# A change to a kernel

A Trainium2 kernel in Tile. Each change is traced through the code before it is run; then its result is given, and at the end why.

## The inputs

From the reference program:

~~~python
D_MODEL = 1024
BATCH = 1
SEQ = 2048
DEPTH = 2
GRID_W = 64
D_GROUP = 256
N_GROUPS = 4
D_MIX = N_GROUPS * D_GROUP
HEAD_DIM = 64
CONV_A_WIDTH = 31
CONV_B_WIDTH = 3
SWA_Q_HEADS = D_GROUP // HEAD_DIM
SWA_KV_HEADS = 2
SWA_WINDOW = 128
SWA_BLOCK = 128
NA_HEADS = D_GROUP // HEAD_DIM
NA_KH_MAX = 8
NA_KW = 16
ROPE_THETA = 10000.0
EPS = 1e-6
NEG_INF = -1e30
SPLIT_SIZES = (
    D_GROUP, D_GROUP, D_GROUP,
    D_GROUP, D_GROUP, D_GROUP, D_GROUP,
    SWA_Q_HEADS * HEAD_DIM, SWA_KV_HEADS * HEAD_DIM,
    SWA_KV_HEADS * HEAD_DIM, D_GROUP,
    NA_HEADS * HEAD_DIM, NA_HEADS * HEAD_DIM,
    NA_HEADS * HEAD_DIM, D_GROUP,
)
D_IN = sum(SPLIT_SIZES)
kernel_name = "hymba_style_bidir_hybrid_encoder"
_drawn_inputs = setup_inputs
def setup_inputs(seed: int = 0) -> dict:
    key = jax.random.key(seed)
    ks = jax.random.split(key, 12)
    f32 = jnp.float32
    x = jax.random.normal(ks[0], (BATCH, SEQ, D_MODEL), f32)
    norm_g = 1.0 + 0.05 * jax.random.normal(ks[1], (DEPTH, D_MODEL), f32)
    w_in = jax.random.normal(ks[2], (DEPTH, D_MODEL, D_IN), f32) * D_MODEL ** -0.5
    w_out = jax.random.normal(ks[3], (DEPTH, D_MIX, D_MODEL), f32) * D_MIX ** -0.5
    conv_a_w = jax.random.normal(ks[4], (DEPTH, CONV_A_WIDTH, D_GROUP), f32) * CONV_A_WIDTH ** -0.5
    conv_a_b = 0.02 * jax.random.normal(ks[5], (DEPTH, D_GROUP), f32)
    ln_a_g = 1.0 + 0.05 * jax.random.normal(ks[6], (DEPTH, D_GROUP), f32)
    ln_a_b = 0.02 * jax.random.normal(ks[7], (DEPTH, D_GROUP), f32)
    conv_b_w = jax.random.normal(ks[8], (DEPTH, CONV_B_WIDTH, D_GROUP), f32) * CONV_B_WIDTH ** -0.5
    swa_sink = jax.random.normal(ks[9], (DEPTH, SWA_Q_HEADS), f32)
    na_rpb = 0.1 * jax.random.normal(ks[10], (DEPTH, NA_HEADS, 2 * NA_KH_MAX - 1, 2 * NA_KW - 1), f32)
    final_norm_g = 1.0 + 0.05 * jax.random.normal(ks[11], (D_MODEL,), f32)
    return {"x": x, "norm_g": norm_g, "w_in": w_in, "w_out": w_out,
            "conv_a_w": conv_a_w, "conv_a_b": conv_a_b, "ln_a_g": ln_a_g, "ln_a_b": ln_a_b,
            "conv_b_w": conv_b_w, "swa_sink": swa_sink, "na_rpb": na_rpb,
            "final_norm_g": final_norm_g}
def setup_inputs(seed=0):
    import zlib
    import numpy as np
    out = dict(_drawn_inputs(seed))
    spreads = {}
    factors = {'conv_a_b': 5.959, 'ln_a_g': 3.703, 'ln_a_b': 8.0, 'swa_sink': 8.0, 'na_rpb': 8.0}
    for name, (base, spread) in spreads.items():
        noise = np.random.default_rng([zlib.crc32(name.encode()), seed]).standard_normal(out[name].shape)
        drawn = base * np.exp(spread * noise) if base else spread * noise
        out[name] = __import__('jax').numpy.asarray(drawn.astype(out[name].dtype))
    for name, factor in factors.items():
        out[name] = (out[name] * factor).astype(out[name].dtype)
    return out
~~~

## The kernel

This version passes the check below. Parts that the changes do not touch are left out, as marked.

~~~python
from contextlib import ExitStack, contextmanager
import concourse.bass as bass
from concourse import mybir
from concourse.masks import make_identity
from concourse._compat import with_exitstack
F32 = mybir.dt.float32
I32 = mybir.dt.int32
F32R = mybir.dt.float32r
AF = mybir.ActivationFunctionType
ALU = mybir.AluOpType
PSUM = bass.MemoryType.PSUM
DRAM = bass.MemoryType.DRAM
DEPTH = 2
SEQ = 2048
DM = 1024
P = 128
KT = DM // P
CH = 512
NCH = SEQ // CH
NET = 28
EPS = 1e-6
BIG = 1e30
DROWS = [(0, 12), (4, 16), (12, 16), (20, 12)]
DCOLS = [(0, 24), (8, 32), (24, 32), (40, 24)]
ROW_M0 = [4, 0, 0, 0]
COL_M0 = [8, 0, 0, 0]
RPW = 47
RPR = 24
TYP = [0, 1, 1, 2]
def window(i, j):
    R, C = DROWS[i][1], DCOLS[j][1]
    return (15, 5, C) if (R, C) == (16, 24) else (R, 4, C)
def mask_layout():
    offs, tot = {}, 0
    for ti, i in enumerate((0, 1, 3)):
        for tj, j in enumerate((0, 1, 3)):
            n = window(i, j)[0] * DCOLS[j][1]
            offs[(ti, tj)] = (tot, n, i, j)
            tot += n
    return offs, tot
MOFF, MTOT = mask_layout()
PG, PAW, PBW, PAB, PLG, PLB = 0, 8, 70, 76, 78, 80
NPAR = 82
GW = 30 + CH + 15
TB, TH, XTB, GA, GB = 6, 2, 4, 4, 4
QSB, PRB, PTB = 2, 3, 2
GRP = 8
RU, RD = 3, 3
PF, UNITS, SPACING = 7, 4, 5
PF_LATE, UNITS_LATE, SPACING_LATE = 4, 5, 3
LEAD = 0.0
KSB, VTB, WB = 3, 3, 3
E_A_U, E_A_V, E_A_Z = 0, 2, 4
E_B_B, E_B_C, E_B_X, E_B_Z = 6, 8, 10, 12
E_C_Q, E_C_K, E_C_V, E_C_Z = 14, 16, 17, 18
E_D_Q, E_D_K, E_D_V, E_D_Z = 20, 22, 24, 26
@with_exitstack
def trunk(ctx, tc, xT, w_in, w_out, par, sink, rpb, fg, trig, cmask, dmask, out):
    nc = tc.nc
    pe, act, dve, pool, sp = nc.tensor, nc.scalar, nc.vector, nc.gpsimd, nc.sync
    def mkpool(name, bufs=1, **kw):
        return ctx.enter_context(tc.tile_pool(name=name, bufs=bufs, **kw))
    const = mkpool("const")
    slot = mkpool("slot")
    wp = mkpool("wp")
    gp = mkpool("gp")
    ap_ = mkpool("attn")
    dr = mkpool("dr", space=DRAM)
    ps = mkpool("ps", space=PSUM)
    uid = [0]
    def T(pool_, shape, dt, tag, bufs, name=None):
        uid[0] += 1
        return pool_.tile(shape, dt, tag=tag, bufs=bufs, name=f"{name or tag}_{uid[0]}")
    def f(ap):
        return ap.bitcast(F32)
    @contextmanager
    def prio(d):
        tc.cur_priority += d
        yield
        tc.cur_priority -= d
    def cs(c):
        return slice(c * CH, (c + 1) * CH)
    def xrows(src, k, c):
        return src[2 * k * P:(2 * k + 2) * P, cs(c)].rearrange("(k p) t -> p k t", p=P)
    from collections import deque
    clk = {"pe": 0.0, "dve": 0.0}
    class Counted:
        def __init__(self, eng):
            self.eng = eng
        def __getattr__(self, name):
            fn = getattr(self.eng, name)
            def call(*a, **kw):
                out = kw.get("out")
                n = 1
                if out is not None:
                    for step in out.ap[1:]:
                        n *= step[1]
                clk["dve"] = max(clk["dve"], clk["pe"] - 1.0) + 0.12 + n * 1.15e-3
                return fn(*a, **kw)
            return call
    dve = Counted(dve)
    def mm(out, lhsT, rhs, start, stop, cost):
        pe.matmul(out=out, lhsT=lhsT, rhs=rhs, start=start, stop=stop)
        clk["pe"] += cost
    par_t = [const.tile([P, NPAR], F32, name=f"par{l}") for l in range(DEPTH)]
    ident = const.tile([P, P], F32, name="ident")
    ones = const.tile([P, P], F32, name="ones")
    cm = const.tile([P, 3 * P], F32, name="cm")
    fg_t = const.tile([P, KT], F32, name="fg_t")
    RC = [const.tile([P, 4 * NCH], F32, name=f"rc{l}") for l in range(DEPTH + 1)]
    def dram(name, shape, dt=F32):
        return dr.tile(shape, dt, name=name)
    LP = []
    for l in range(DEPTH):
        L = {"par": par_t[l]}
        L["aw"] = L["par"][:, PAW:PAW + 62]
        L["bw"] = L["par"][:, PBW:PBW + 6]
        for nm, w in (("lbh", 2), ("lbq", 2), ("sink", 4), ("nsink", 4)):
            L[nm] = const.tile([P, w], F32, name=f"{nm}{l}")
        L["KD"] = [dram(f"KD{l}_{p}", [2, P, SEQ]) for p in range(2)]
        L["QD"] = [dram(f"QD{l}_{p}", [2, 64, SEQ // P, 2 * P]) for p in range(2)]
        L["KC"] = [dram(f"KC{l}", [2, P, SEQ])]
        L["QC"] = [dram(f"QC{l}_{p}", [2, 64, SEQ // P, 2 * P]) for p in range(2)]
        L["VC"] = dram(f"VC{l}", [P, 2, SEQ // P, P])
        L["VD"] = [dram(f"VD{l}_{p}", [64, 32, 2 * P]) for p in range(2)]
        L["G"] = [dram(f"G{l}_{e}", [P, SEQ]) for e in range(8)]
        L["Y"] = [dram(f"Y{l}_{e}", [P, 2, SEQ]) for e in range(4)]
        L["X"] = dram(f"X{l}", [DM, SEQ])
        L["rep"] = dram(f"rep{l}", [P, 4 * RPR * RPW])
        L["bias"] = dram(f"bias{l}", [4, P, MTOT])
        LP.append(L)
    evs, bg, units, taps = [], [], [], deque()
    waiting, done = deque(), set()
    gap = [0]
    pace = {"spacing": SPACING, "units": UNITS, "pf": PF}
    def advance(lst):
        for g in list(lst):
            if next(g, "end") == "end":
                lst.remove(g)
    def point():
        advance(evs)
        advance(units)
        gap[0] += 1
        if waiting and gap[0] >= pace["spacing"] and len(units) < pace["units"] and waiting[0][0]() :
            gap[0] = 0
            g = waiting.popleft()[1]()
            units.append(g)
            next(g)
        advance(bg)
        while taps and clk["dve"] < clk["pe"] + LEAD:
            if next(taps[0], "end") == "end":
                taps.popleft()
    def idle_until(cond):
        n = 0
        while not cond():
            point()
            clk["pe"] += 1.8
            n += 1
            assert n < 4000, "nothing more happens"
    def hold(n):
        for _ in range(n):
            yield
    def split(src, hi, lo, eng=None):
        act.copy(out=hi, in_=src)
        (eng or dve).tensor_tensor(out=lo, in0=src, in1=f(hi), op=ALU.subtract)
    def pairs(pool_, dt, tag, nb, n=4):
        ts = [T(pool_, [P, 2, CH], dt, tag, nb) for _ in range(n)]
        return [t[:, i] for t in ts for i in range(2)]
    def new_slot(s):
        return (pairs(slot, F32R, f"s{s}h", 4), pairs(slot, F32R, f"s{s}l", 4))
    def whole(v, k):
        a = v[k]
        return bass.AP(tensor=a.tensor, offset=a.offset, ap=[a.ap[0], [CH, 2], [1, CH]])
# ... lines 174 to 187 left out
    def col_sums(ps_, x, n):
        for b in range(0, n, P):
            m = min(P, n - b)
            mm(ps_[:m, b // P:b // P + 1], x[:, b:b + m], ones[:, 0:1], True, True, 0.1)
    def spread(r, n):
        rb = T(ps, [P, CH], F32, "s", 2, "rb")
        for b in range(0, n, P):
            m = min(P, n - b)
            mm(rb[:, b:b + m], r[:m, b // P:b // P + 1].broadcast_to([m, P]), ident[:m, :m], True, True, 0.12)
        return rb
    def rstd_steps(l, c, acc, key):
        pt = T(ps, [P, CH], F32, "s", 2, "cs")
        col_sums(pt, acc, CH)
        yield
        rsqrt_cols(RC[l][:, 4 * c:4 * c + 4], pt[:, 0:4], DM)
        done.add(key)
    def load_x(l, c, split_rows=False):
        src = xT if l == 0 else LP[l - 1]["X"]
        xts = []
        for k in range(KT // 2):
            t = T(gp, [P, 2, CH], F32, "xt", XTB)
            sp.dma_start(out=t, in_=xrows(src, k, c))
            xts += [t[:, 0], t[:, 1]]
        return xts
    def stat_steps(c, xts):
        acc = T(gp, [P, CH], F32, "t", TB, "acc")
        for k in range(KT):
            if k == 0:
                act.activation(out=acc, in_=xts[k], func=AF.Square)
            else:
                sq = T(gp, [P, CH], F32, "t", TB, "sq")
                act.activation(out=sq, in_=xts[k], func=AF.Square)
                (dve if c == 0 else pool).tensor_tensor(out=acc, in0=acc, in1=sq, op=ALU.add)
            if k % 2:
                yield
        yield from rstd_steps(0, c, acc, ("rc", 0, c))
    def stat_stream(c):
        xts = load_x(0, c)
        yield from hold(8)
        yield from stat_steps(c, xts)
    staged = {}
    def scale_steps(l, c, xts, per=2):
        rb = spread(RC[l][:, 4 * c:4 * c + 4], CH)
        yield
        rs = T(gp, [P, CH], F32, "t", TB, "rs")
        act.copy(out=rs, in_=rb)
        yield
        for k in range(KT):
            dve.scalar_tensor_tensor(out=xts[k], in0=xts[k], scalar=LP[l]["par"][:, PG + k:PG + k + 1], in1=rs,
                                     op0=ALU.mult, op1=ALU.mult)
            if k % per == per - 1:
                yield
        staged[(l, c)] = xts
    def stage_steps(l, c):
        while ("rc", l, c) not in done:
            yield
        xts = load_x(l, c)
        yield from hold(3)
        yield from scale_steps(l, c, xts)
    acts = {}
    def place_steps(l, c, s):
        while (l, c) not in staged:
            yield
        xts = staged.pop((l, c))
        hi, lo = new_slot(s)
        for k in range(KT):
            split(xts[k], hi[k], lo[k], pool if k % 2 else dve)
            if k % 2:
                yield
        acts[(l, c)] = (hi, lo)
    def place_y_steps(l, c, s):
        hi, lo = new_slot(s)
        for e in range(0, KT, 2):
            sp.dma_start(out=whole([f(x) for x in lo], e), in_=LP[l]["Y"][e // 2][:, :, cs(c)])
        yield from hold(2)
        for e in range(KT):
            split(f(lo[e]), hi[e], lo[e], pool if e % 2 else dve)
            if e % 2:
                yield
        acts[("y", l, c)] = (hi, lo)
    def put_k(dst, c, hl):
        sp.dma_start(out=dst[:, :, cs(c)].rearrange("s r t -> r s t"), in_=f(hl))
    def put_q(dst, c, hl):
        sp.dma_start(out=dst[:, :, 4 * c:4 * c + 4].rearrange("h r b x -> (h r) b x"),
                     in_=f(hl).rearrange("p b s q -> p b (s q)"))
    def ev_dk(l, p, c, pt):
        hl = T(gp, [P, 2, CH], F32R, "t2", TH)
        split(pt, hl[:, 0], hl[:, 1])
        yield
        put_k(LP[l]["KD"][p], c, hl)
    def ev_dq(l, p, c, pt):
        hl = T(gp, [P, 4, 2, P], F32R, "t2", TH)
        t = hl[:, :, 1]
        act.activation(out=f(t).rearrange("p j (a b) -> p a j b", a=8), func=AF.Copy, scale=-0.125,
                       in_=pt.rearrange("p (a j b) -> p a j b", j=4, a=8))
        split(f(t), hl[:, :, 0], t)
        yield
        put_q(LP[l]["QD"][p], c, hl)
    trigs = {}
    def load_trig(c):
        trigs[c] = T(gp, [P, 2, CH], F32, "xt", XTB, "trig")
        sp.dma_start(out=trigs[c], in_=trig[:, :, cs(c)])
    def ev_rope(l, kind, p, c, pt):
        sc = -0.125 if kind == "q" else 1.0
        hl = T(gp, [P, 4, 2, P], F32R, "t2", TH, "rhl")
        s0, s1 = (hl[:, :, 0], hl[:, :, 1]) if kind == "q" else (hl[:, 0:2], hl[:, 2:4])
        if kind == "k":
            s0, s1 = (x.rearrange("p a b t -> p (a b) t") for x in (s0, s1))
        raw, sw = f(s0), f(s1)
# ... lines 297 to 307 left out
        yield
        if kind == "q":
            put_q(LP[l]["QC"][p], c, hl)
        else:
            put_k(LP[l]["KC"][0], c, hl.rearrange("p (s a) b t -> p s (a b t)", s=2))
    def turned(pt):
        vt = T(gp, [P, CH], F32, "t", TB, "vt")
        act.copy(out=vt, in_=pt)
        yield
        tp = T(ps, [P, CH], F32, "pt", 2, "tv")
        for b in range(4):
            pe.transpose(out=tp[:, b * P:(b + 1) * P], in_=vt[:, b * P:(b + 1) * P], identity=ident)
        yield
        return tp
    def ev_vc(l, c, pt):
        tp = yield from turned(pt)
        hv = T(gp, [P, 8 * P], F32R, "t2", TH, "hv")
        hvv = hv.rearrange("t (g b s e) -> t b g s e", g=2, s=2, e=64)
        split(tp.rearrange("t (b g e) -> t b g e", g=2, e=64), hvv[:, :, :, 0, :], hvv[:, :, :, 1, :])
        yield
        sp.dma_start(out=LP[l]["VC"][:, :, 4 * c:4 * c + 4].rearrange("t g b x -> t g (b x)"),
                     in_=f(hv).rearrange("t (g y) -> t g y", g=2))
    def ev_vd(l, p, c, pt):
        tp = yield from turned(pt)
        hv = T(gp, [P, 4, 2, 2, 64], F32R, "t2", TH, "hv")
        split(tp.rearrange("t (b h e) -> t b h e", h=2, e=64), hv[:, :, :, 0, :], hv[:, :, :, 1, :])
        yield
        dst = LP[l]["VD"][p][:, 8 * c:8 * c + 8].rearrange("w (b a) x -> a w b x", a=2)
        for a in range(2):
            sp.dma_start(out=dst[a], in_=f(hv)[64 * a:64 * a + 64].rearrange("t b h s e -> t b (h s e)"))
    def tanh_half(pt):
        th = T(gp, [P, CH], F32, "t", TB, "th")
        act.activation(out=th, in_=pt, func=AF.Tanh, scale=0.5)
        return th
    def gate(pt):
        th = tanh_half(pt)
        g2 = T(gp, [P, CH], F32, "t", TB, "g2")
        dve.scalar_tensor_tensor(out=g2, in0=th, scalar=1.0, in1=pt, op0=ALU.add, op1=ALU.mult)
        return g2
    def ev_z(l, e, c, pt):
        g2 = gate(pt)
        yield
        sp.dma_start(out=LP[l]["G"][e][:, cs(c)], in_=g2)
    held, accs, gprev = {}, {}, {}
    def ev_av(l, e, c, pt):
        held[("th", e, c)] = tanh_half(pt)
        yield
    def ev_au(l, e, c, pt):
        L = LP[l]
        g = T(gp, [P, GW], F32, "gA", GA)
        if c == 0:
            dve.memset(g[:, 0:30], 0.0)
        else:
            dve.tensor_copy(out=g[:, 0:30], in_=gprev[(l, e)])
        if c == NCH - 1:
            dve.memset(g[:, 30 + CH:], 0.0)
        dve.scalar_tensor_tensor(out=g[:, 30:30 + CH], in0=held.pop(("th", e, c)), scalar=1.0, in1=pt,
                                 op0=ALU.add, op1=ALU.mult)
        if c < NCH - 1:
            gp_ = T(gp, [P, 30], F32, f"gp{e}", 2)
            dve.tensor_copy(out=gp_, in_=g[:, CH:CH + 30])
            gprev[(l, e)] = gp_
        taps.append(tap_steps(l, e, c, g))
        yield
    def tap_steps(l, e, c, g):
        L = LP[l]
# ... lines 374 to 379 left out
        for k in range(1, 31):
            dve.scalar_tensor_tensor(out=a[:, :n], in0=g[:, k:k + n], scalar=w[:, e * 31 + k:e * 31 + k + 1],
                                     in1=a[:, :n], op0=ALU.mult, op1=ALU.add)
            yield
        accs[(l, e, c)] = a
        if (l, 0, c) in accs and (l, 1, c) in accs:
            bg.append(ln_steps(l, c))
    def ln_steps(l, c):
        while ("az", l, c) not in done:
            yield
        a = [accs.pop((l, e, c)) for e in range(2)]
        yield from conv_ln(l, c * CH - 15, CH, [x[:, :CH] for x in a])
        if c == NCH - 1:
            yield from conv_ln(l, SEQ - 15, 15, [x[:, CH:CH + 15] for x in a])
        done.add(("yA", l, c))
    def conv_ln(l, t0, n, a):
        L = LP[l]
        s = T(gp, [P, CH], F32, "t", TB, "lns")
        pool.tensor_tensor(out=s[:, :n], in0=a[0], in1=a[1], op=ALU.add)
        yield
# ... lines 400 to 405 left out
        yield
        s2 = T(gp, [P, CH], F32, "t", TB, "lns2")
        s3 = s
        act.activation(out=s2[:, :n], in_=a[0], func=AF.Square)
# ... lines 410 to 423 left out
        rb = spread(r, n)
        yield
        for e in range(2):
            dve.scalar_tensor_tensor(out=a[e], in0=a[e], scalar=L["par"][:, PLG + e:PLG + e + 1], in1=rb[:, :n],
                                     op0=ALU.mult, op1=ALU.mult)
        yield
        v0 = max(0, -t0)
        for e in range(2):
            g2 = T(gp, [P, CH], F32, "t", TB, "ga")
            sp.dma_start(out=g2[:, v0:n], in_=L["G"][e][:, t0 + v0:t0 + n])
            th = s2
            act.activation(out=th[:, :n], in_=a[e], func=AF.Tanh, scale=0.5, bias=L["lbh"][:, e:e + 1])
            tb = T(gp, [P, CH], F32, "t", TB, "lntb")
            act.activation(out=tb[:, :n], in_=a[e], func=AF.Identity, bias=L["lbq"][:, e:e + 1], scale=0.25)
            yield
            dve.scalar_tensor_tensor(out=tb[:, :n], in0=th[:, :n], scalar=1.0, in1=tb[:, :n], op0=ALU.add, op1=ALU.mult)
            yield
            pool.tensor_tensor(out=tb[:, v0:n], in0=tb[:, v0:n], in1=g2[:, v0:n], op=ALU.mult)
            yield
            yield
            sp.dma_start(out=L["Y"][0][:, e, t0 + v0:t0 + n], in_=tb[:, v0:n])
    bprev = {}
    def ev_bc(l, e, c, pt):
        t = T(gp, [P, CH], F32, "t", TB, "bc")
        act.copy(out=t, in_=pt)
        held[("bc", e, c)] = t
        yield
    def ev_bx(l, e, c, pt):
        cx = T(gp, [P, CH + 3], F32, "gB", GB, "cx")
        if c == 0:
            dve.memset(cx[:, 0:2], 0.0)
# ... lines 455 to 465 left out
    def ev_bz(l, e, c, pt):
        held[("bz", e, c)] = gate(pt)
        yield
    def ev_bb(l, e, c, pt):
        L = LP[l]
        bgt = T(gp, [P, CH + 3], F32, "gB", GB, "bg")
        if c == 0:
            dve.memset(bgt[:, 0:1], 0.0)
# ... lines 474 to 482 left out
        w = L["bw"]
        a = T(gp, [P, CH + 3], F32, "gB", GB, "accB")
        dve.tensor_scalar(out=a[:, :n], in0=cx[:, 0:n], scalar1=w[:, e * 3:e * 3 + 1], scalar2=None, op0=ALU.mult)
        for k in (1, 2):
# ... lines 487 to 493 left out
        sp.dma_start(out=L["Y"][1][:, e, t0 + v0:t0 + n], in_=a[:, v0:n])
        yield
        done.add(("yB", l, e, c))
    def softmax(S, t, add, mn, sm, init):
        dve.tensor_tensor_reduce(out=t, in0=S, in1=add, scale=1.0, scalar=init,
                                 op0=ALU.add, op1=ALU.min, accum_out=mn)
    def load_q(q, c, b):
        qs = T(ap_, [P, 4, P], F32R, "qs", QSB)
        for d in range(2):
            sp.dma_start(out=f(qs)[64 * d:64 * d + 64].rearrange("r (h s) t -> r h (s t)", h=2),
                         in_=q[:, :, 4 * c + b].rearrange("h r x -> r h x"))
        return qs
    ctxs = {}
    def ctx_d(l, i, p):
        L = LP[l]
        r0, nr = DROWS[i]
        ks = []
        for hh in range(2):
            k = T(ap_, [P, 2 * CH], F32, "ks", KSB).bitcast(F32R)
            sp.dma_start(out=f(k)[:, :nr * 64], in_=L["KD"][p][:, 64 * hh:64 * hh + 64, r0 * 64:(r0 + nr) * 64])
            ks.append(k)
        g = T(ap_, [P, CH], F32, "ag", 2)
        sp.dma_start(out=g, in_=L["G"][6 + p][:, cs(i)])
        return ks, g
    def ctx_c(l, c, g):
        L = LP[l]
        b0, b1 = max(0, 4 * c - 1), min(SEQ // P, 4 * c + 5)
        ks = T(ap_, [P, 2 * CH], F32, "ks", KSB).bitcast(F32R)
        sp.dma_start(out=f(ks)[:, :(b1 - b0) * P], in_=L["KC"][0][:, 64 * g:64 * g + 64, b0 * P:b1 * P])
        v = T(ap_, [P, 6, P], F32R, "vt", VTB)
        sp.dma_start(out=f(v)[:, :b1 - b0], in_=L["VC"][:, g, b0:b1])
        gt = T(ap_, [P, CH], F32, "ag", 2)
        sp.dma_start(out=gt, in_=L["G"][4 + g][:, cs(c)])
        return ks, v, gt
    def unit(l, kind, c, p, j):
        L = LP[l]
        if kind == "d":
            if j == 0:
                ctxs["d"] = ctx_d(l, c, p)
            kss, g = ctxs["d"]
            r0 = DROWS[c][0]
            c0 = DCOLS[j][0]
            R, rr, C = window(c, j)
            nk, kw, n = R // rr, rr * C, R * C
            o = MOFF[(TYP[c], TYP[j])][0]
            qs = load_q(L["QD"][p], c, j)
            t = T(ap_, [P, 2, CH], F32, "prob", PRB)
            sp.dma_start(out=t[:, :, :n], in_=L["bias"][2 * p:2 * p + 2, :, o:o + n].rearrange("h q n -> q h n"))
            yield from hold(pace["pf"] - 2)
            v = T(ap_, [P, 4, 2 * P], F32R, "vt", VTB)
            sp.dma_start(out=f(v)[:kw, :nk], in_=L["VD"][p][c0:c0 + C, r0:r0 + R].rearrange(
                "w (r g) x -> r w (g x)", r=rr))
            yield from hold(2)
        else:
            if j == 0:
                ctxs["c"] = ctx_c(l, c, p)
            ks, v, g = ctxs["c"]
            b0 = max(0, 4 * c - 1)
            b = 4 * c + j
            k0, k1 = max(0, b - 1), min(SEQ // P, b + 2)
            nk, kw, n = k1 - k0, P, (k1 - k0) * P
            m0 = (k0 - b + 1) * P
            qs = load_q(L["QC"][p], c, j)
            yield from hold(pace["pf"])
            t = T(ap_, [P, 2, CH], F32, "prob", PRB)
        mn = T(ap_, [P, 2], F32, "mn", 4)
        sm = T(ap_, [P, 2], F32, "sm", 4)
        Ss = []
        for hh in range(2):
            S = T(ps, [P, CH], F32, "s", 2)
            for s in range(2):
                if kind == "d":
                    Sv = S[:, :n].rearrange("q (g r c) -> q g r c", r=rr, c=C)
                    kv = kss[hh][:, :R * 64].rearrange("e (r g w) -> e g r w", r=rr, w=64)[:, :, :, c0:c0 + C]
                else:
                    Sv, kv = S[:, :n], ks[:, (k0 - b0) * P:(k1 - b0) * P]
                mm(Sv, qs[:, 2 * hh + s, :], kv, s == 0, s == 1, 0.19)
            Ss.append(S)
        yield
        for hh in range(2):
            if kind == "d":
                softmax(Ss[hh][:, :n], t[:, hh, :n], t[:, hh, :n], mn[:, hh:hh + 1], sm, 3e38)
            else:
                softmax(Ss[hh][:, :n], t[:, hh, :n], cm[:, m0:m0 + n], mn[:, hh:hh + 1], sm,
                        L["nsink"][:, 2 * p + hh:2 * p + hh + 1])
        if kind == "c":
            es = T(ap_, [P, 2], F32, "es", 4)
            dve.tensor_tensor(out=es, in0=mn, in1=L["sink"][:, 2 * p:2 * p + 2], op=ALU.add)
        yield
        for hh in range(2):
            act.activation(out=t[:, hh, :n], in_=t[:, hh, :n], func=AF.Exp, bias=mn[:, hh:hh + 1], scale=-1.0,
                           accum_out=sm[:, hh:hh + 1])
        if kind == "c":
            act.activation(out=es, in_=es, func=AF.Exp)
        yield
        if kind == "c":
            dve.tensor_tensor(out=sm, in0=sm, in1=es, op=ALU.add)
        dve.reciprocal(out=sm, in_=sm)
        for hh in range(2):
            act.activation(out=t[:, hh, :n], in_=t[:, hh, :n], func=AF.Copy, scale=sm[:, hh:hh + 1])
        yield
        yield
        tps = []
        for q0 in range(0, nk, 2):
            nb = min(2, nk - q0)
            tp = T(ps, [P, 2, 2, P], F32, "pt", 2)
            for b_ in range(nb):
                for hh in range(2):
                    kb = q0 + b_
                    pe.transpose(out=tp[:kw, b_, hh, :], in_=t[:, hh, kb * kw:(kb + 1) * kw], identity=ident)
                    clk["pe"] += 0.09
            tps.append((tp, nb))
        yield
        tiles = []
        for tp, nb in tps:
            pt = T(ap_, [P, 4, 2, P], F32R, "pth", PTB)
            src = tp.rearrange("k b h q -> k (b h) q")[:kw, :2 * nb]
            split(src, pt[:kw, :2 * nb, 0, :], pt[:kw, :2 * nb, 1, :])
            for b_ in range(nb):
                tiles.append([pt[:kw, 2 * b_ + hh].rearrange("k s q -> k (s q)") for hh in range(2)])
        yield
        yield
        O = T(ps, [P, 2, 2, P], F32, "o", 1)
        for hh in range(2):
            for kb in range(nk):
                vv = v[:kw, kb, P * hh:P * hh + P] if kind == "d" else v[:, k0 - b0 + kb, :]
                mm(O[:, hh].rearrange("e s q -> e (s q)"), vv, tiles[kb][hh], kb == 0, kb == nk - 1, 0.126)
        yield
        u = T(ap_, [64, 2, P], F32, "ou", 1)
        y = T(ap_, [P, P], F32, "oy", 1)
        act.copy(out=u, in_=O[64:128, :, 0, :])
        dve.tensor_tensor(out=u, in0=O[0:64, :, 0, :], in1=u, op=ALU.add)
        for hh in range(2):
            dve.tensor_tensor(out=y[64 * hh:64 * hh + 64], in0=O[0:64, hh, 1, :], in1=u[:, hh], op=ALU.add)
        yield
        if kind == "d":
            w = g.rearrange("e (a w) -> e a w", w=64)[:, :, 16 * j:16 * j + 16]
            yv = y.rearrange("e (a b) -> e a b", b=16)
        else:
            w, yv = g[:, j * P:(j + 1) * P], y
        dve.scalar_tensor_tensor(out=w, in0=yv, scalar=0.5, in1=w, op0=ALU.mult, op1=ALU.mult)
        yield
        if j == 3:
            yield
            sp.dma_start(out=L["Y"][3 if kind == "d" else 2][:, p, cs(c)], in_=g)
        done.add((kind, l, c, p, j))
    def add_units(l, kind, c, ready):
        built = ("bias", 0 if (l, c) == (0, 0) else 1)
        for p in range(2):
            for j in range(4):
                waiting.append((lambda: ready in done and built in done, lambda p=p, j=j: unit(l, kind, c, p, j)))
    def bias_steps(l):
        L = LP[l]
        W = 4 * RPR * RPW
        sp.dma_start(out=L["rep"], in_=rpb[l:l + 1, :].broadcast_to([P, W]))
        yield from hold(4)
        n = 15 * RPW + 32
        Ms = []
        for h in range(4):
            M = T(ap_, [P, 2 * CH], F32, "ks", KSB, "bm") if h < 3 else T(ap_, [P, 2 * CH], F32, "vt", VTB, "bm")
            base = L["rep"][0:1, :]
            src = bass.AP(tensor=base.tensor, offset=base.offset + h * RPR * RPW + 7 * RPW + 15,
                          ap=[[16 * W - RPW, 8], [W - 1, 16], [1, n]])
            sp.dma_start(out=M[:, :n], in_=src)
            Ms.append(M[:, :16 * RPW].rearrange("p (r c) -> p r c", c=RPW))
        for (o, sz, i, j) in MOFF.values():
            R, rr, C = window(i, j)
            mk = T(ap_, [P, CH], F32, "pth", PTB, "bmk")
            sp.dma_start(out=mk[:, :sz], in_=dmask[:, o:o + sz])
            r0, c0 = ROW_M0[i], COL_M0[j]
            mkv = mk[:, :sz].rearrange("p (g r c) -> p g r c", r=rr, c=C)
            yield
            yield
            for p in range(2):
                t = T(ap_, [P, 2, CH], F32, "prob", PRB, "bmo")
                for hh in range(2):
                    pool.tensor_tensor(out=t[:, hh, :sz].rearrange("p (g r c) -> p g r c", r=rr, c=C), in0=mkv,
                                       in1=Ms[2 * p + hh][:, r0:r0 + R, c0:c0 + C].rearrange(
                                           "p (r g) c -> p g r c", r=rr), op=ALU.subtract)
                yield
                sp.dma_start(out=L["bias"][2 * p:2 * p + 2, :, o:o + sz].rearrange("h q n -> q h n"), in_=t[:, :, :sz])
        done.add(("bias", l))
    stat = {}
    def xo_tile(l, c, dt):
        src = xT if l == 0 else LP[l - 1]["X"]
        if l == DEPTH - 1:
            if c % 2 == 0:
                if dt % 2 == 0:
                    held["xx"] = T(gp, [P, 2, CH], F32, "xt", XTB, "xf")
                    sp.dma_start(out=held["xx"], in_=xrows(src, dt // 2, c))
                return held["xx"][:, dt % 2]
            x = (T(gp, [P, GW], F32, "gA", GA, "xf") if dt >= 4 else T(gp, [P, CH + 3], F32, "gB", GB, "xf"))[:, :CH]
        else:
            x = T(gp, [P, CH + 3], F32, "gB", GB, "xo")[:, :CH]
        sp.dma_start(out=x, in_=src[dt * P:(dt + 1) * P, cs(c)])
        return x
    xos = {}
    def ev_out(l, dt, c, pt):
# ... lines 692 to 694 left out
        if l < DEPTH - 1:
            sp.dma_start(out=LP[l]["X"][dt * P:(dt + 1) * P, cs(c)], in_=x)
        if dt == 0:
            acc = stat[(l, c)] = T(gp, [P, CH], F32, "sa", 1, "acc")
            act.activation(out=acc, in_=x, func=AF.Square)
        else:
            acc = stat[(l, c)]
            sq = T(gp, [P, CH], F32, "t", TB, "sq")
            act.activation(out=sq, in_=x, func=AF.Square)
            dve.tensor_tensor(out=acc, in0=acc, in1=sq, op=ALU.add)
        if dt == KT - 1:
            yield
            yield from rstd_steps(l + 1, c, acc, ("rc", l + 1, c))
            if l == DEPTH - 1:
                yield
                rb = spread(RC[l + 1][:, 4 * c:4 * c + 4], CH)
                yield
                rs = T(gp, [P, CH], F32, "t", TB, "rs")
                act.copy(out=rs, in_=rb)
                yield
                for k in range(KT):
                    xk = xos[(l, c, k)]
                    dve.scalar_tensor_tensor(out=xk, in0=xk, scalar=fg_t[:, k:k + 1], in1=rs, op0=ALU.mult, op1=ALU.mult)
                    sp.dma_start(out=out[k * P:(k + 1) * P, cs(c)], in_=xk)
                    if k % 2:
                        yield
    def load_w(job):
        raw = job["raw"] = T(wp, [P, KT, P], F32, "wraw", 2)
        sp.dma_start(out=raw, in_=job["src"])
    def split_w(job, hf):
        ws = job.setdefault("ws", [])
        ws.append((T(wp, [P, 4, P], F32R, "whi", WB), T(wp, [P, 4, P], F32R, "wlo", WB)))
        split(job["raw"][:, hf * 4:hf * 4 + 4, :], ws[hf][0], ws[hf][1], pool)
    jobs = []
    def job(src, keys, ev, pre=None, post=None):
        jobs.append({"src": src, "keys": keys, "ev": ev, "pre": pre, "post": post})
    def run(j):
        jb = jobs[j]
        nxt = jobs[j + 1:j + 3]
        if jb["pre"]:
            jb["pre"]()
        idle_until(lambda: all(k in acts for k in jb["keys"]))
        pts = [T(ps, [P, CH], F32, "mm", 3) for _ in jb["keys"]]
        seq = []
        for hf in range(2):
            for k_, pt in zip(jb["keys"], pts):
                a = acts[k_]
                for k in range(4):
                    for wi, ai in ((0, 0), (0, 1), (1, 0)):
                        seq.append((k_, pt, hf, wi, k, a[ai][4 * hf + k]))
        n = dict.fromkeys(jb["keys"], 0)
        work = [lambda: len(nxt) > 1 and load_w(nxt[1]), lambda: nxt and split_w(nxt[0], 0),
                lambda: nxt and split_w(nxt[0], 1)]
        step = 1 if len(pts) == 1 else 2
        for i, (k_, pt, hf, wi, k, rhs) in enumerate(seq):
            mm(pt, jb["ws"][hf][wi][:, k, :], rhs, n[k_] == 0, n[k_] == 3 * KT - 1, 0.228)
            n[k_] += 1
            if i % GRP == GRP - 1:
                g = i // GRP
                point()
                if g % step == 0 and g // step < 3:
                    work[g // step]()
                for k2, p2 in zip(jb["keys"], pts):
                    if n.get(k2) == 3 * KT:
                        n[k2] = -1
                        evs.append(jb["ev"](k2[-1], p2))
        if jb["post"]:
            jb["post"]()
    def wtile(l, et):
        return w_in[l, et]
    def in_jobs(l, half):
        A, B = ((0, 1), (2, 3))[half]
        D = [(E_D_K, lambda p: lambda c, pt: ev_dk(l, p, c, pt)),
             (E_D_V, lambda p: lambda c, pt: ev_vd(l, p, c, pt)),
             (E_D_Q, lambda p: lambda c, pt: ev_dq(l, p, c, pt)),
             (E_D_Z, lambda p: lambda c, pt: ev_z(l, 6 + p, c, pt))]
        lst = [(et + p, ev(p), None) for et, ev in D for p in range(2)]
        C = [(E_C_K, lambda c, pt: ev_rope(l, "k", 0, c, pt), lambda: [load_trig(c) for c in (A, B)]),
             (E_C_V, lambda c, pt: ev_vc(l, c, pt), None),
# ... lines 774 to 776 left out
             (E_C_Z + 1, lambda c, pt: ev_z(l, 5, c, pt), None)]
        Aa = []
        for e in range(2):
            Aa += [(E_A_V + e, lambda c, pt, e=e: ev_av(l, e, c, pt), None),
                   (E_A_U + e, lambda c, pt, e=e: ev_au(l, e, c, pt), None)]
        for e in range(2):
            Aa.append((E_A_Z + e, lambda c, pt, e=e: ev_z(l, e, c, pt), None))
        Bb = []
        for e in range(2):
            Bb += [(E_B_C + e, lambda c, pt, e=e: ev_bc(l, e, c, pt), None),
                   (E_B_X + e, lambda c, pt, e=e: ev_bx(l, e, c, pt), None),
                   (E_B_Z + e, lambda c, pt, e=e: ev_bz(l, e, c, pt), None),
                   (E_B_B + e, lambda c, pt, e=e: ev_bb(l, e, c, pt), None)]
        if half == 0:
            order = lst + C + Aa + Bb
            marks = {7: ("qd", l, 0), 13: ("qc", l, 0), 19: [("az", l, 0), ("az", l, 1)]}
        else:
            order = lst + Aa + C + Bb
            marks = {7: ("qd", l, 1), 13: [("az", l, 2), ("az", l, 3)], 19: ("qc", l, 1)}
        def mark(i):
            ks = marks[i] if isinstance(marks[i], list) else [marks[i]]
            def late():
                yield from hold(8)
                for k in ks:
                    done.add(k)
            bg.append(late())
        N = len(order)
        def emit(i, keys, last):
            et, ev, pre = order[i]
            job(wtile(l, et), keys, ev, pre if keys[0][-1] == A or len(keys) == 2 else None,
                (lambda: mark(i)) if last and i in marks else None)
        for i in range(RU):
            emit(i, [(l, A)], False)
# ... lines 810 to 813 left out
        for i in range(N - RD, N):
            emit(i, [(l, A)], False)
        first = len(jobs) - 1
        for i in range(N - RD, N):
            emit(i, [(l, B)], True)
        return first, len(jobs) - 1
    def out_jobs(l, half):
        ends = []
        for c in ((0, 1), (2, 3))[half]:
            for dt in range(KT):
                def pre(dt=dt, c=c):
                    if l == DEPTH - 1 and c % 2:
                        idle_until(lambda: not taps)
                    def get():
                        if dt == 0:
                            yield from hold(2)
                        for d in ((0, 1, 2) if dt == 0 else (dt + 2,)):
                            if d < KT:
                                xos[(l, c, d)] = xo_tile(l, c, d)
                    bg.append(get())
                job(w_out[l, dt], [("y", l, c)], lambda c_, pt, dt=dt: ev_out(l, dt, c_, pt), pre, None)
            ends.append(len(jobs) - 1)
        return ends
    def y_ready(l, c):
        need = [(k, l, c, p, j) for k in "dc" for p in range(2) for j in range(4)]
        for cc in {c, min(c + 1, NCH - 1)}:
            need += [("yA", l, cc)] + [("yB", l, e, cc) for e in range(2)]
        return all(k in done for k in need)
    def then(i, *gens):
        old = jobs[i]["post"]
        def post():
            if old:
                old()
            for g in gens:
                bg.append(g())
        jobs[i]["post"] = post
    def y_place(l, c, s):
        def g():
            while not y_ready(l, c):
                yield
            yield from hold(2)
            yield from place_y_steps(l, c, s)
        return g
# ... lines 857 to 864 left out
    def after_trig(l, c):
        return lambda: stage_steps(l, c)
# ... lines 867 to 878 left out
    then(o01[1], lambda: stage_steps(1, 3), pl(1, 3, 1))
    then(o10[0], y_place(1, 2, 0))
    then(o10[1], y_place(1, 3, 1))
    def late():
        pace.update(spacing=SPACING_LATE, units=UNITS_LATE, pf=PF_LATE)
        return
        yield
    then(i10[1], late)
    for l in range(DEPTH):
        add_units(l, "d", 0, ("qd", l, 0))
        add_units(l, "c", 0, ("qc", l, 0))
        if l == 0:
            waiting.append((lambda: not units, lambda: bias_steps(1)))
        for kind, c in (("d", 1), ("d", 2), ("c", 1), ("c", 2), ("d", 3), ("c", 3)):
            add_units(l, kind, c, ("q" + kind, l, 1))
    with tc.manual_schedule():
        x0 = load_x(0, 0)
        sp.dma_start(out=par_t[0], in_=par[0])
        load_w(jobs[0])
        x1 = []
        for k in range(4):
            t = (T(ap_, [P, 2, CH], F32, "prob", PRB) if k < PRB else
                 T(ap_, [P, 2 * CH], F32, "ks", KSB).rearrange("p (k t) -> p k t", k=2))
            sp.dma_start(out=t, in_=xrows(xT, k, 1))
            x1 += [t[:, 0], t[:, 1]]
        load_w(jobs[1])
        make_identity(nc, ident)
# ... lines 906 to 915 left out
        def second():
            yield from stat_steps(1, x1)
            yield from scale_steps(0, 1, x1)
            yield from place_steps(0, 1, 1)
        def consts():
            yield from hold(3)
            sp.dma_start(out=cm, in_=cmask)
            sp.dma_start(out=fg_t, in_=fg)
            for l, L in enumerate(LP):
                if l > 0:
                    sp.dma_start(out=L["par"], in_=par[l])
                sp.dma_start(out=L["sink"], in_=sink[l:l + 1, :].broadcast_to([P, 4]))
            yield from hold(6)
            for l, L in enumerate(LP):
                w = L["par"][:, PAW:PBW + 6]
# ... lines 931 to 934 left out
        def early():
            while (0, 1) not in acts:
                yield
            yield from bias_steps(0)
        def stats23():
            while (0, 1) not in acts:
                yield
            yield from stat_stream(2)
            yield from stat_stream(3)
        bg.extend([second(), consts(), early(), stats23()])
        for j in range(len(jobs)):
            run(j)
        idle_until(lambda: not (evs or units or bg or taps or waiting))
def _constants():
    import numpy as np
# ... lines 950 to 952 left out
    cos = np.ascontiguousarray(np.tile(c, (4, 1)))
# ... lines 954 to 961 left out
        R, rr, C = window(i, j)
        qr, qc = 8 * i + a, 16 * j + b
        r0, c0 = np.clip(qr - 4, 0, 24), np.clip(qc - 8, 0, 48)
# ... lines 965 to 971 left out
def kernel(**inputs):
# ... lines 973 to 977 left out
    def vec(a):
        return a.reshape(DEPTH, -1, P).transpose(0, 2, 1)
    def taps(a):
        return a.reshape(DEPTH, a.shape[1], 2, P).transpose(0, 3, 2, 1).reshape(DEPTH, P, -1)
    par = np.concatenate([vec(g["norm_g"]), taps(g["conv_a_w"]), taps(g["conv_b_w"]), vec(g["conv_a_b"]),
# ... lines 983 to 998 left out
    for name, a in ins:
        a = np.ascontiguousarray(a)
        arrays[f"in_{name}_dram"] = a
        args.append(nc.dram_tensor(f"in_{name}_dram", a.shape, mybir.dt.from_np(a.dtype), kind="ExternalInput").ap())
    args.append(nc.dram_tensor("out_0_dram", (DM, SEQ), F32, kind="ExternalOutput").ap())
# ... lines 1004 to 1008 left out
~~~

## The check

Each version is built for the chip and then run in the instruction-level simulator with its race detector on. The run must end, and the outputs must be finite and agree with the reference within bounds. A version can fail by a data race, a semaphore race, a deadlock, NaN or inf, wrong values, a read of memory that it has not written, or a refusal by the build. The simulator fills memory that was never written with NaN and refuses most reads of bytes that still belong to an earlier tile. Tile gives a tile its slot at its first write; tiles of one tag take their slots in the order in which the code first writes them, while other ready work may be reordered; a deadlock over slots is found when the kernel is built. The race detector takes semaphore waits and drains, with what follows from them, as order. Queue order serves between TensorE's matmuls and transposes, except in the row-tile case below; on another engine it does not order a compute instruction's write after an earlier compute instruction's read, whatever the distance. It also counts as data races, when nothing orders them, two engines on one PSUM bank and 32-partition quadrant, reads included; two matmuls from different row tiles of one tiling mode into one bank and quadrant; and two Pool instructions in which different Q7 cores both read or both write the same 16 partitions, the cores being counted from each operand's start partition. A wait on an engine's compute instruction covers its earlier compute instructions. Most reads of SBUF or PSUM bytes last written under another tensor's name are refused, padding included.

## Change 1, to the kernel above

~~~diff
--- before.py
+++ after.py
@@ -47,8 +47,9 @@
 GRP = 8
 RU, RD = 3, 3
 PF, UNITS, SPACING = 7, 4, 5
-PF_LATE, UNITS_LATE, SPACING_LATE = 4, 5, 3
+PF_LATE, UNITS_LATE, SPACING_LATE = 3, 6, 2
 LEAD = 0.0
+DBG = 1
 KSB, VTB, WB = 3, 3, 3
 E_A_U, E_A_V, E_A_Z = 0, 2, 4
 E_B_B, E_B_C, E_B_X, E_B_Z = 6, 8, 10, 12
@@ -130,7 +131,7 @@
         L["bias"] = dram(f"bias{l}", [4, P, MTOT])
         LP.append(L)
     evs, bg, units, taps = [], [], [], deque()
-    waiting, done = deque(), set()
+    waiting, done = [], set()
     gap = [0]
     pace = {"spacing": SPACING, "units": UNITS, "pf": PF}
     def advance(lst):
@@ -141,11 +142,15 @@
         advance(evs)
         advance(units)
         gap[0] += 1
-        if waiting and gap[0] >= pace["spacing"] and len(units) < pace["units"] and waiting[0][0]() :
-            gap[0] = 0
-            g = waiting.popleft()[1]()
-            units.append(g)
-            next(g)
+        if waiting and gap[0] >= pace["spacing"] and len(units) < pace["units"]:
+            group = next((w for w in waiting if w[0]()), None)
+            if group:
+                gap[0] = 0
+                g = group[1].popleft()()
+                if not group[1]:
+                    waiting.remove(group)
+                units.append(g)
+                next(g)
         advance(bg)
         while taps and clk["dve"] < clk["pe"] + LEAD:
             if next(taps[0], "end") == "end":
@@ -640,8 +645,8 @@
     def add_units(l, kind, c, ready):
         built = ("bias", 0 if (l, c) == (0, 0) else 1)
         for p in range(2):
-            for j in range(4):
-                waiting.append((lambda: ready in done and built in done, lambda p=p, j=j: unit(l, kind, c, p, j)))
+            waiting.append((lambda: ready in done and built in done,
+                            deque(lambda p=p, j=j: unit(l, kind, c, p, j) for j in range(4))))
     def bias_steps(l):
         L = LP[l]
         W = 4 * RPR * RPW
@@ -733,6 +738,7 @@
         nxt = jobs[j + 1:j + 3]
         if jb["pre"]:
             jb["pre"]()
+        if DBG: print(j, jb["keys"], "pe %.0f dve %.0f" % (clk["pe"], clk["dve"]), "taps", len(taps), "accs", list(accs), "units", len(units), "waiting", len(waiting), "evs", len(evs), "bg", [g.__name__ for g in bg])
         idle_until(lambda: all(k in acts for k in jb["keys"]))
         pts = [T(ps, [P, CH], F32, "mm", 3) for _ in jb["keys"]]
         seq = []
@@ -888,9 +894,10 @@
         add_units(l, "d", 0, ("qd", l, 0))
         add_units(l, "c", 0, ("qc", l, 0))
         if l == 0:
-            waiting.append((lambda: not units, lambda: bias_steps(1)))
-        for kind, c in (("d", 1), ("d", 2), ("c", 1), ("c", 2), ("d", 3), ("c", 3)):
-            add_units(l, kind, c, ("q" + kind, l, 1))
+            waiting.append((lambda: not units, deque([lambda: bias_steps(1)])))
+        for c in (1, 2, 3):
+            add_units(l, "d", c, ("qd", l, 1))
+            add_units(l, "c", c, ("qc", l, 1))
     with tc.manual_schedule():
         x0 = load_x(0, 0)
         sp.dma_start(out=par_t[0], in_=par[0])
~~~

### Trace

1. The hunks in order.
 - The `_LATE` constants become 3, 6, 2, which affects only `pace` after job `i10[1]`. `DBG = 1` is new.
 - `waiting` becomes a list of (condition, deque) groups.
 - `point()` takes the first group whose condition holds, where it used to test only `waiting[0]`.
 - `add_units` makes one group of four units per `p`.
 - `run` prints a line.
 - `bias_steps(1)` becomes a one-element group with condition `not units`.
 - The d and c groups of chunks 1 to 3 are interleaved.
 - Touched through the unit order: tags `ks` (3), `vt` (3), `prob` (3), `pth` (2), `qs`, `ag`, the PSUM tags `s`, `pt`, `o`, and `ctxs`.

2. The print. It reads `clk`, `taps`, `accs`, `units`, `waiting`, `evs` and `bg`, and uses `g.__name__`. Entries of `bg` are generators, which have that attribute. It emits no instruction, so it closes here.

3. The group mechanics. `group[1].popleft()()` builds the generator, and an emptied group is removed by `waiting.remove(group)`. Removal compares tuples that hold distinct lambdas and deques, and identity matches the chosen one. The lambda in `deque(lambda p=p, j=j: ... for j in range(4))` binds `p` and `j`. The Python is sound.

4. Can same-kind groups now mix and spoil `ctxs`? `ctxs["d"]` is set when the j=0 unit starts, and it is read at each later unit's first `next`. A d group could be preempted only by an earlier d group becoming ready in its middle. For layer 0, `d,0` precedes `d,1`, and `("qd",0,0)` is marked by jobs of the first half, long before `("qd",0,1)`. A c group can cut into a d group, but it has its own key. In `ks` a d context takes two slots and a c context one, so three in all. This place is not where the weight lies.

5. Which group is first ready at the start? The layer-0 list begins d0p0, d0p1, c0p0, c0p1, bias(1). At the first points `done` contains neither `("qd",0,0)` nor `("bias",0)`. The mark for qd comes after a late job plus `hold(8)`, and bias 0 is built by `early()`, which waits for `(0,1) in acts`. So the four unit groups fail their test. The bias group's test is `lambda: not units`, and `units` is empty, so it is true. Before the change `waiting[0][0]()` hid that test behind the d0 and c0 units. Now `bias_steps(1)` is picked as soon as `gap[0] >= 5`, at point 5 at the latest.

6. Points counted by hand, with units advanced before `bg`.
 - Point 5: `bias_steps(1)` issues its `rep` DMA and takes the first yield of `hold(4)`.
 - Points 6, 7, 8: the remaining holds.
 - Point 9: four M tiles are written, h=0..2 in `ks` and h=3 in `vt`. The first `mk` is written in `pth`.
 - Point 11: the first `bmo` is written in `prob` by Pool.
 - `second()`: `stat_steps` yields at points 1 to 4, `col_sums` falls at 5, and `rsqrt_cols` and `spread` fall at 6. The rs copy is at 7, the scales at 8 to 11, and `place_steps` splits pairs at 12, 13, 14 and 15.
 The lines between `make_identity` and `second()` are left out. They run before `bg.extend`, and any points called there could only make bias(1) earlier relative to `second()`.

7. What do the slots hold at point 11? Before the jobs, x1 took three `prob` tiles (k < PRB) and one `ks` tile. The first `bmo` reuses the slot of `x1[0], x1[1]`. That tile is last read at point 12, by `split(xts[k], ..., pool if k % 2 else dve)` with k=1 on Pool. The `bmo` write is a Pool instruction at point 11, coded ahead of that Pool read. Likewise M for h=2 takes the `ks` slot of `x1[6], x1[7]`, which is read until point 15. Under code order on Pool, the write waits for a read behind it on its own queue. Could reordering of ready work save this? The split does not depend on the bmo, so if the builder moved it ahead, this particular wait would open. What `tc.manual_schedule()` permits is not printed, so a second cycle is worth testing.

8. The second cycle, bias(0) against bias(1). `early()` starts `bias_steps(0)` once `(0,1) in acts`, about point 16. After `hold(4)`, about point 20, it writes its own Ms: three `ks` tiles and one `vt`. `bias_steps(1)` takes about four points per mask over nine masks (`MOFF` has 3 × 3), so it runs from point 9 to roughly point 45. At point 20 it has used about three masks. Its M tiles in `ks` are still to be read, since every later `bmo` reads `Ms[2 * p + hh]`.
 - M of bias(0), h=0, needs one of the three `ks` slots. All three are held by bias(1)'s Ms until its last masks (the tags `bm` are names only; the tag is `ks`).
 - bias(0)'s first `bmo` reads that M, so it cannot be written before bias(1)'s last mask.
 - About point 22 bias(0)'s first `bmo` (tag `prob`) is coded, ahead of bias(1)'s remaining six or so masks' `bmo` tiles, also in `prob`.
 - Tiles of one tag are first written in code order. So bias(1)'s later `bmo` writes wait for bias(0)'s first, which waits for the release of bias(1)'s M, which waits for those same later `bmo` reads.
 The cycle closes on itself whatever other work is reordered. The `pth` tag (PTB = 2) repeats it: the `mk` tiles of bias(0) hold slots that bias(1) needs next. Both subtracts are also on Pool, and both sets of DMAs are on the SP queue, so engine order adds to the block.

9. Does anything keep bias(0) back until bias(1) is done? `early()` tests only `(0, 1) not in acts`. The `done` key `("bias", 1)` is tested only by unit groups. No line orders the two builders. Before the change bias(1) began only after the first d0 and c0 units, which required `("bias", 0)`, so the two never overlapped.

10. The other changed places. The late pace hunk sets `pf` to 3, so `hold(pace["pf"] - 2)` becomes `hold(1)`, which is legal. The interleaved d and c order for chunks 1 to 3 changes tile order in `ks`, `vt` and `prob`. It only matters if the build gets that far.

11. Weighing. No operand or address is illegal, and wrong values cannot be reached before the slots are given. The cycle of step 8 exists on every schedule that respects tag order, and step 7 adds a likely earlier one on Pool. The forecast is a deadlock over slots found when the kernel is built, caused by `lambda: not units` being true at the start under the new search.

Verdict before the run: it deadlocks (chance of passing: 4 in 100).

### Result

The version deadlocked.

~~~text
DeadlockException: Deadlock detected!
Tile bm_69_431 (needed by I-432, InstDMACopy from kernel.py::662) is waiting for a slot of tag 'ks' of pool 'attn' (bufs=3); all of that tag's slots are held by bm_67_427, bm_68_429, ks_9_161.
Tile whi_100_554 (needed by I-556, InstTensorCopy from kernel.py::169) is waiting for a slot of tag 'whi' of pool 'wp' (bufs=3); all of that tag's slots are held by whi_65_415, whi_72_439, whi_97_539.
If the tiles on a line above must be live at the same time, raise bufs= for their tag or give some of them another tag.
  line 1011, in kernel: with _tile.TileContext(nc, schedule_with_timeline_sim=True) as tc:
~~~

## Trying a fix

Step 7: bm_69_431 is M for h=2, and ks_9_161 is the tile of x1[6], x1[7]. Step 5's `not units` let bias(1) start; it must follow every layer-0 d0/c0 unit. Also `ag` (2): regrouping lets c1 split a d group, and UNITS_LATE 6 starts a third context early.

~~~diff
--- before.py
+++ after.py
@@ -48,5 +48,5 @@
 RU, RD = 3, 3
 PF, UNITS, SPACING = 7, 4, 5
-PF_LATE, UNITS_LATE, SPACING_LATE = 3, 6, 2
+PF_LATE, UNITS_LATE, SPACING_LATE = 4, 5, 3
 LEAD = 0.0
 DBG = 1
@@ -148,6 +148,7 @@
                 gap[0] = 0
                 g = group[1].popleft()()
-                if not group[1]:
-                    waiting.remove(group)
+                waiting.remove(group)
+                if group[1]:
+                    waiting.insert(0, group)
                 units.append(g)
                 next(g)
@@ -895,5 +896,6 @@
         add_units(l, "c", 0, ("qc", l, 0))
         if l == 0:
-            waiting.append((lambda: not units, deque([lambda: bias_steps(1)])))
+            waiting.append((lambda: not units and all((k, 0, 0, p, j) in done for k in "dc" for p in range(2)
+                                                      for j in range(4)), deque([lambda: bias_steps(1)])))
         for c in (1, 2, 3):
             add_units(l, "d", c, ("qd", l, 1))
~~~

The sixteen `done` keys hold bias(1) behind bias(0) and all of d0 and c0; later groups need `("bias", 1)`. A started group moves to the front and stays whole. The old late pace keeps a third `ag` load behind the first group's last store in steady flow. First-ready search and chunk interleaving stay. The risk is new d and c neighbours sharing `vt` and `prob`, or an unlucky pace switch between two groups. Chance of passing: 77 in 100.

The patched version passed the check.

The run confirms that the three hunks together let the build end and the check pass; it was not run on a chip. The patch cures the fault for the check. It gives up the whole late pace of 3, 6, 2, and lets no ready group cut into a started one. No run tested the `ag` reasoning or either hunk made for it: "starts a third context early" was read from the code, and neither hunk is proven necessary. The try's "it must follow every layer-0 d0/c0 unit" is stricter than the message shows: the reported wait needs only that the splits of the start-up tiles come ahead of bias(1)'s Ms.

## Why change 1 failed

By the check's rule, a tile needs a free slot of its tag at its first write. Before the change `waiting[0][0]()` kept `bias_steps(1)` behind the d0 and c0 units, whose d0 needs `("bias", 0)`; `bias_steps(0)` in turn waits for `(0, 1) in acts`, so the splits of the start-up tiles came ahead of both builders' tiles in the code. First-ready search removed that protection, and the sixteen `done` keys restore it. The message does not print what keeps the last readers of `ks_9_161` back. A likely rest of the cycle, inferred from the code, is that bias(1)'s first mask load stands behind the load of `bm_69_431` on the SP queue, and that its first Pool subtract, which needs that mask, is coded ahead of the Pool split that reads `x1[7]`. The message's second line, on `whi`, is not traced here; part of the start-up code is left out.

On a chip. The build stops while the instructions are being ordered, so no program exists and nothing reaches a chip.

The trace in hindsight. The forecast of a deadlock was right. Step 5 decided it, and step 7 named the `ks` slot that the message reports. Step 8 was made decisive but is not the reported cycle: its "All three are held by bias(1)'s Ms" is false here, since two were, with the start-up tile third. Step 11 rested the verdict on "The cycle of step 8 exists on every schedule", a state that this build never reached, though its "step 7 adds a likely earlier one" was right. Step 7's doubt about reordering concerned its `prob` wait, which the message does not name. Whether step 8's overlap would deadlock alone was not run; the patched version orders the two builders, so it cannot arise there.

To carry over. When a scheduler changes from testing only the head of a list to taking the first ready entry, evaluate each entry's condition at the first trip: one such as `not units` may have been safe only because of its place. Then check which start-up tiles still hold the slots of the tags it writes.
